# A change to a kernel

A Trainium2 kernel in raw Bass. Each change is traced through the code before it is run; then its result is given, and at the end why.

## The inputs

From the reference program:

~~~python
D_MODEL = 1024
BATCH = 1
SEQ = 1024
DEPTH = 1
N_MIXERS = 2
RMS_EPS = 1e-6
DN_HEAD_DIM = 128
DN_HEADS = D_MODEL // DN_HEAD_DIM
DN_WIDTH = DN_HEADS * DN_HEAD_DIM
DN_CONV = 4
DN_CHUNK = 64
DN_IN = 4 * DN_WIDTH + 2 * DN_HEADS
SWA_HEAD_DIM = 64
SWA_HEADS = D_MODEL // SWA_HEAD_DIM
SWA_KV_HEADS = SWA_HEADS // 8
SWA_GROUP = SWA_HEADS // SWA_KV_HEADS
SWA_QKV = (SWA_HEADS + 2 * SWA_KV_HEADS) * SWA_HEAD_DIM
WINDOW = 128
SWA_BLOCK = WINDOW
NUM_BUCKETS = 32
MAX_DISTANCE = 128
D_FF = 4 * D_MODEL
N_DN_LAYERS = (DEPTH + N_MIXERS - 1) // N_MIXERS
N_SWA_LAYERS = DEPTH // N_MIXERS
CTX_LEN = 256
GRID_W = 64
ATT_HEADS = 8
ATT_KV_HEADS = 2
ATT_GROUP = ATT_HEADS // ATT_KV_HEADS
ATT_HEAD_DIM = 64
ATT_WIDTH = ATT_HEADS * ATT_HEAD_DIM
ATT_KV_WIDTH = ATT_KV_HEADS * ATT_HEAD_DIM
AXIS_DIM = ATT_HEAD_DIM // 2
ROPE_THETA = 10000.0
Q_BLOCK = 128
HG_HEADS = 4
HG_HEAD_DIM = 128
HG_WIDTH = HG_HEADS * HG_HEAD_DIM
MIX_WIDTH = ATT_WIDTH + HG_WIDTH
CHUNK = 64
def setup_inputs(seed=0):
    out = dict(first_inputs(seed))
    for name, value in second_inputs(seed + 1).items():
        if name != "x":
            out[name + "_2"] = value
    return out
def setup_inputs(seed=0):
    import zlib
    import numpy as np
    out = dict(_drawn_inputs(seed))
    spreads = {}
    factors = {'norm_mix': 2.803,
     'norm_mlp': 3.233,
     'norm_final': 2.931,
     'dn_norm_w': 4.665,
     'ctx_2': 8.0,
     'c_ctx_2': 4.302,
     'b_mod_2': 2.704,
     'g_norm1_2': 8.0,
     'g_q_2': 8.0,
     'g_k_2': 8.0,
     'lb_raw_2': 8.0,
     'g_hg_2': 8.0,
     'g_norm2_2': 8.0,
     'g_final_2': 2.732}
    for name, (base, spread) in spreads.items():
        noise = np.random.default_rng([zlib.crc32(name.encode()), seed]).standard_normal(out[name].shape)
        drawn = base * np.exp(spread * noise) if base else spread * noise
        out[name] = __import__('jax').numpy.asarray(drawn.astype(out[name].dtype))
    for name, factor in factors.items():
        out[name] = (out[name] * factor).astype(out[name].dtype)
    return out
~~~

## The kernel

This version passes the check below. Parts that the changes do not touch are left out, as marked.

~~~python
from contextlib import ExitStack
import numpy as np
import concourse.bass as bass
import concourse.mybir as mybir
F32 = mybir.dt.float32
F32R = mybir.dt.float32r
U32 = mybir.dt.uint32
ALU = mybir.AluOpType
ACT = mybir.ActivationFunctionType
AX = mybir.AxisListType
D = 1024
T = 1024
TC = 256
TA = T + TC
KT = 8
H1 = 8
# ... lines 17 to 22 left out
def _par(name, n, at=[0]):
# ... lines 24 to 41 left out
    def up(self, *event):
        self.n += self.step
        assert not event or event not in self.table, event
        self.table[event] = self.n
        return self.sem, self.step
    def at(self, *event):
        return self.sem, self.step if self.known is None else self.known[event]
# ... lines 49 to 69 left out
def mlp_plan(n_ff, ring, group=4):
    plan, done = [], 0
# ... lines 72 to 81 left out
def unit_list():
# ... lines 83 to 101 left out
    units += [("w_out", m, 1024) for m in range(8)]
    return units
UNITS = unit_list()
UNIT = {(name, i): j for j, (name, i, cols) in enumerate(UNITS)}
def mix_steps(on):
    on.mix_tile(0)
    yield None
    on.mix_tile(1)
    yield None
    yield None
    for k in range(KT - 1):
        if 0 < k < KT - 2:
            on.mix_tile(k + 1)
        for part in range(2):
# ... lines 116 to 127 stand in the diff
        j = 4 * h + which
        self.on.unit(j)
        for k in range(KT):
            self.on.piece(j, k, 0)
# ... lines 132 to 134 left out
        self.on.done(j, h, which)
        if which == 3:
            self.ready.add((h, 3))
        else:
            self.taps += [(h, which, t) for t in range(5)]
    def projections(self):
        for h in range(1, H1):
            while self.head < h - 1:
                yield "idle"
            for which in range(4):
# ... lines 145 to 158 stand in the diff
            if step is self:
                self.steps = None
            elif step == "idle":
                return
    def until(self, h, which):
        while (h, which) not in self.ready:
            self.fill()
    def finish(self):
        while self.steps is not None or self.taps:
            self.fill()
class GlaSide:
    def __init__(self, on, steps):
        self.on = on
        self.stage = -1
        self.ready, self.done = set(), set()
        self.steps = steps(self)
# ... lines 175 to 189 left out
        for _ in range(n):
# ... lines 191 to 231 left out
def piece_steps(k, part, ctx):
    n = 3 if ctx else 2
    if 0 < k < KT - 1:
        steps = [(j, i) for i in range(3) for j in range(n)]
    else:
        steps = [(j, i) for j in range(n) for i in range(3)]
# ... lines 238 to 243 left out
class Wide:
    def __init__(self, j0, n_ff, blocks):
        self.j0, self.blocks, self.na = j0, blocks, n_ff
# ... lines 247 to 254 left out
        self.steps = [(v, i) for v in range(2) for i in range(4)] + [(v, i) for v in range(2, n - 2) for i in range(7)]
# ... lines 256 to 271 left out
    def which(self, s, i):
# ... lines 273 to 316 left out
class Kernel:
    def __init__(self, nc, a, out, scratch, known):
        self.nc, self.a, self.out, self.scratch, self.known = nc, a, out, scratch, known
# ... lines 320 to 329 left out
        at, n = PAR[name]
# ... lines 331 to 333 left out
    def put(self, at, shape, dt=F32):
# ... lines 335 to 366 left out
    def memory(self):
# ... lines 368 to 378 left out
        self.b_hi, self.b_lo = (sb([128, KT, T], F32R) for _ in range(2))
# ... lines 380 to 423 left out
        with second:
            with ExitStack() as at:
# ... lines 426 to 442 left out
                a, b, c = (self.raw[(UNIT["win", 14] + i) % RAW] for i in range(3))
                self.prob = [a[:, 0:512], a[:, 512:1024], b[:, 0:512]]
                self.vraw = [c[:, 0:512], c[:, 512:1024], b[:, 512:768]]
            with ExitStack() as gl:
                self.iv = [sb([128, 10, 128], ctx=gl) for _ in range(2)]
                self.B = {n: sb([128, T], ctx=gl) for n in ("hq", "g", "at", "sf", "sb", "sq")}
                self.B |= {n: sb([128, TA], ctx=gl) for n in ("ff0", "ff1", "fb0", "fb1")}
                self.B |= {n: sb([128, TA], ctx=gl) for n in ("kf", "kb")}
                self.qbf, self.kfb = sb([128, 2, T], ctx=gl), sb([128, T], ctx=gl)
                self.B |= {"qb": self.qbf[:, 0, :], "qf": self.qbf[:, 1, :]}
                self.masks = sb([128, 7 * 128], ctx=gl)
                self.small = sb([128, 32], ctx=gl)
                self.s0 = [sb([128, 128], ctx=gl) for _ in range(2)]
# ... lines 456 to 463 stand in the diff
        self.maskl = new("masks_loaded", 16)
        self.xl = [new(f"x{k}_loaded", 16) for k in range(KT)]
        self.wl = [new(f"weights{i}_loaded", 16) for i in range(RAW)]
        self.wlx = new("weights_extra_loaded", 16)
        self.rdl = [new(f"weights_rider{i}_loaded", 16) for i in range(2)]
        self.rtl = new("inner_rider_loaded", 16)
        self.hst = [new(f"inner{i}_stored", 16) for i in range(3)]
        self.tl = [new(f"inner{i}_loaded", 16) for i in range(RING_T)]
        self.wh, self.ww = new("weights_high"), new("weights_low")
        self.gm = new("product_done")
        four = lambda stage: [new(f"{stage}_{e}") for e in ("pe", "act", "dve", "pool")]
        self.n1, self.dn, self.mm1, self.b2 = four("norm1"), four("delta"), four("mlp1"), four("norm2")
        self.aq, self.at, self.gs, self.mm2 = four("qkv"), four("attend"), four("gla"), four("mlp2")
        self.rowst, self.dtl, self.egl = (new(n, 16) for n in ("rows_stored", "decay_loaded", "start_loaded"))
        self.odl = [new(f"delta{i}_stored", 16) for i in range(2)]
        self.pol = [new(f"mixed{i}_loaded", 16) for i in range(3)]
        self.modl = [new(f"mod{i}_loaded", 16) for i in range(2)]
        self.xst, self.ropel = new("x_stored", 16), new("rope_loaded", 16)
        self.stack = [new(f"stack{i}_copied", 16) for i in range(3)]
        self.attst = [new(f"attention{i}_stored", 16) for i in range(4)]
        self.glast, self.outst = new("gla_stored", 16), new("out_stored", 16)
        self.n_w = dict.fromkeys("SVD", 0)
    def sp_weights(self, e, upto):
# ... lines 487 to 497 left out
    def act_weights(self, e, upto):
        while self.n_w["S"] < min(upto, len(UNITS)):
            j = self.n_w["S"]
            cols = UNITS[j][2]
            e.wait_ge(*self.wl[j % RAW].at(j))
            if j >= SPL:
                e.wait_ge(*self.gm.at(j - SPL))
            e.activation(self.whi[j % SPL][:, 0:cols], self.raw[j % RAW][:, 0:cols], ACT.Copy).then_inc(*self.wh.up(j))
            self.n_w["S"] += 1
    def dve_weights(self, e, upto):
        while self.n_w["V"] < min(upto, len(UNITS)):
            j = self.n_w["V"]
            cols = UNITS[j][2]
            e.wait_ge(*self.wh.at(j))
            e.tensor_tensor(self.wlo[j % SPL][:, 0:cols], self.raw[j % RAW][:, 0:cols],
                            self.whi[j % SPL][:, 0:cols].bitcast(F32), ALU.subtract).then_inc(*self.ww.up(j))
            self.n_w["V"] += 1
    def gemm_piece(self, e, ps, j, k, part, hi, lo, w0=0, first=True, last=True):
# ... lines 516 to 536 left out
    def pe_start(self, e):
        P, A, V, G = self.n1
        S = self.psl[3]
        for k in range(KT + 1):
# ... lines 541 to 546 left out
            if k < KT:
# ... lines 548 to 552 left out
                if k == KT - 1:
                    ins.then_inc(*self.gm.up(0))
# ... lines 555 to 564 left out
            if k:
# ... lines 566 to 571 left out
                else:
                    ins.then_inc(*self.gm.up(1))
        self.pe_first(e)
    def pe_first(self, e):
        P, A, V, G = self.dn
        S = self.psl[3]
        ident = self.con("ident")
        flat = lambda ap: ap.rearrange("p a b -> p (a b)")
# ... lines 580 to 583 left out
        for k in range(KT + 1):
            for j in (2, 3):
                i = k - j + 2
                if 0 <= i < KT:
# ... lines 588 to 594 left out
                    if i == KT - 1:
                        ins.then_inc(*self.gm.up(j))
            if k == 3:
                e.wait_ge(*V.at("g4"))
                e.matmul(S[:, 512:576], self.con("triu"), flat(self.g1), start=True, stop=True).then_inc(*P.up("gc"))
            if k == 4:
                e.wait_ge(*V.at("gcum"))
                e.matmul(S[:, 0:64], self.con("sel"), flat(self.gcum), start=True, stop=True).then_inc(*P.up("gs"))
                e.transpose(S[0:64, 640:768], flat(self.gcum), ident).then_inc(*P.up("gr"))
    def act_start(self, e):
        P, A, V, G = self.n1
# ... lines 606 to 628 left out
    def act_first(self, e):
        P, A, V, G = self.dn
        S = self.psl[3]
        bt, gt = self.d["x0"], self.d_gt
        on = ActDelta(self, e)
        def tile(k):
            e.wait_ge(*(self.n1[0].at("k", k) if k < KT - 1 else self.gm.at(1)))
            e.wait_ge(*self.n1[2].at("z", k))
            e.activation(self.b_hi[:, k, :], self.d_nz[k % 3], ACT.Copy).then_inc(*self.n1[1].up("h", k))
# ... lines 638 to 654 left out
        on.tap(0, 0, 0)
# ... lines 656 to 658 left out
        e.activation(self.egc, self.gcum, ACT.Exp).then_inc(*A.up("egc"))
        e.wait_ge(*P.at("gs"))
        e.activation(self.gl.rearrange("p a b -> p (a b)"), S[:, 0:64], ACT.Exp).then_inc(*A.up("gl"))
        e.wait_ge(*P.at("gr"))
# ... lines 663 to 676 stand in the diff
    def dve_start(self, e):
        P, A, V, G = self.n1
        for b in self.d_pad:
            e.memset(b[:, 0:3], 0.0).then_inc(*V.up("pad", b is self.d_pad[1]))
        e.wait_ge(*A.at("wba"))
        e.tensor_tensor(self.d_wc[:, :, 16:32], self.par("wba").rearrange("p (k c) -> p k c", c=16),
                        self.d_wc[:, :, 0:16].bitcast(F32), ALU.subtract).then_inc(*V.up("wba"))
        for k in range(KT):
            e.wait_ge(*A.at("h0", k))
            e.scalar_tensor_tensor(out=self.b_lo[:, k, :], in0=self.d_x[:, k, :], scalar=self.par("norm_mix")[:, k:k + 1],
                                   in1=self.b_hi[:, k, :].bitcast(F32), op0=ALU.mult,
                                   op1=ALU.subtract).then_inc(*V.up("l0", k))
# ... lines 689 to 697 left out
    def dve_first(self, e):
        P, A, V, G = self.dn
        S, gt = self.psl[3], self.d_gt
        flat = lambda ap: ap.rearrange("p a b -> p (a b)")
        t1, t2, t3 = self.g1, self.g2, self.g3
        on = DveDelta(self, e)
# ... lines 704 to 715 left out
        e.tensor_tensor(self.b_lo[:, 0, :], self.d_nz[0], self.b_hi[:, 0, :].bitcast(F32),
                        ALU.subtract).then_inc(*self.n1[2].up("l", 0))
# ... lines 718 to 746 left out
        e.tensor_copy(flat(self.gcum), S[:, 512:576]).then_inc(*V.up("gcum"))
        tile(7)
        on.tap(0, 0, 1)
        on.tap(0, 0, 2)
# ... lines 751 to 765 stand in the diff
        for k in range(1, KT - 1):
            e.wait_ge(*A.at("sq", k))
            if k > 1:
                e.wait_ge(*G.at("acc", k - 1))
            e.tensor_tensor(self.d_acc, self.d_sq[0] if k == 1 else self.d_acc, self.d_sq[k % 2],
                            ALU.add).then_inc(*G.up("acc", k))
        for k in range(1, KT):
            e.wait_ge(*A.at("h", k))
            e.tensor_tensor(self.b_lo[:, k, :], self.d_nz[k % 3], self.b_hi[:, k, :].bitcast(F32),
                            ALU.subtract).then_inc(*G.up("l", k))
    def sp_delta(self, e):
        P, A, V, G = self.dn
# ... lines 778 to 783 stand in the diff
        e.wait_ge(*self.rowst.at("rows"))
        row(0, 0, self.d["dt"], self.dtl)
        row(0, 1, self.d["eg"], self.egl)
        for h in range(H1):
            self.sp_weights(e, 4 * h + 9)
            if h + 1 < H1:
                e.wait_ge(*V.at("lt", h, 1))
                row(h + 1, 0, self.d["dt"], self.dtl)
# ... lines 792 to 801 stand in the diff
        P, A, V, G = self.dn
# ... lines 803 to 814 stand in the diff
                if step is self:
# ... lines 816 to 825 stand in the diff
        ns = range(4 * f, 4 * f + 4)
        D0, D1 = self.psl[2], self.psl[3]
        q, k, v = self.d_set[h % 2]
        d, ident = self.d, self.con("ident")
# ... lines 830 to 908 left out
    def pe_delta_rest(self, e, h, side):
        P, A, V, G = self.dn
# ... lines 911 to 914 left out
        def turn(f):
# ... lines 916 to 919 left out
        for n in range(8):
# ... lines 921 to 944 left out
            if n < 7:
                side.fill(1 if h < H1 - 1 else 0)
        side.fill(6)
        turn(1)
        side.fill(3)
    def act_delta(self, e):
        P, A, V, G = self.dn
# ... lines 952 to 957 stand in the diff
        side.finish()
        for f in range(2):
            self.act_mix_last(e, self.mm1, "dn_out", f, V.at("of", H1 - 1, f))
        for s in self.dn:
            e.wait_ge(*s.end())
    def act_decay(self, e, h):
        P, A, V, G = self.dn
        e.wait_ge(*G.at("dd", h))
        e.activation(self.d["dt"], self.d["dt"], ACT.Exp).then_inc(*A.up("dt", h))
    def act_delta_half(self, e, h, f, side):
        P, A, V, G = self.dn
# ... lines 969 to 1019 left out
        e.activation(self.d_set[h % 2][1][:, hs], D1[:, hs], ACT.Copy, scale=-1.0).then_inc(*A.up("wt", h, f))
        yield
    def act_delta_rest(self, e, h, side):
        P, A, V, G = self.dn
# ... lines 1024 to 1032 left out
        for n in range(8):
# ... lines 1034 to 1036 left out
            if n < 7:
                side.fill(1 if h < H1 - 1 else 0)
            if n == 1 and h + 1 < H1:
                self.act_decay(e, h + 1)
            if n == 3:
                square(0)
            if n == 4:
# ... lines 1044 to 1049 stand in the diff
        P, A, V, G = self.dn
# ... lines 1051 to 1056 stand in the diff
        side.finish()
        for f in range(2):
            self.dve_mix_last(e, self.mm1, "dn_out", f)
        for s in self.dn:
            e.wait_ge(*s.end())
    def dve_delta_half(self, e, h, f, side):
        P, A, V, G = self.dn
# ... lines 1064 to 1071 left out
        e.tensor_tensor(d["at"][:, hs], D0[:, hs], d["dt"][:, hs], ALU.mult).then_inc(*V.up("at", h, f))
# ... lines 1073 to 1125 left out
        P, A, V, G = self.dn
# ... lines 1127 to 1180 left out
    def pool_delta(self, e):
        P, A, V, G = self.dn
# ... lines 1183 to 1195 left out
        def decay(h):
            d3 = d["dt"].rearrange("p (n m) -> p n m", n=8)
            e.wait_ge(*self.dtl.at(h))
            e.tensor_tensor(d3, d3, self.gcum[:, :, h][:, :, None].broadcast_to([128, 8, 128]), ALU.subtract).then_inc(*G.up())
# ... lines 1200 to 1206 left out
        for h in range(H1):
# ... lines 1208 to 1213 left out
            for lv in range(2, 7):
# ... lines 1215 to 1226 left out
                if lv in (4, 5):
                    f = lv - 4
                    hs = slice(512 * f, 512 * f + 512)
                    q = self.d_set[h % 2][0]
                    e.wait_ge(*P.at("qtr", h, f))
                    e.wait_ge(*self.egl.at(h))
                    e.tensor_tensor(q[:, hs], q[:, hs], d["eg"][:, hs], ALU.mult).then_inc(*G.up("qd", h, f))
            if h + 1 < H1:
                decay(h + 1)
# ... lines 1236 to 1241 stand in the diff
        return self.z[0] if u[1] == 5 else self.iv[(u[1] - 10) % 2].rearrange("p a b -> p (a b)")
    def sp_mix(self, e, sig, name, free):
        for k in range(KT - 1):
            for sem in free(k):
# ... lines 1246 to 1271 stand in the diff
        e.wait_ge(*made)
        e.activation(self.b_hi[:, KT - 1, c], self.heads[name][1][:, c], ACT.Copy).then_inc(*sig[1].up("ph", KT - 1, half))
    def dve_mix_last(self, e, sig, name, half):
        c = slice(512 * half, 512 * half + 512)
        e.wait_ge(*sig[1].at("ph", KT - 1, half))
        e.tensor_tensor(self.b_lo[:, KT - 1, c], self.heads[name][1][:, c], self.b_hi[:, KT - 1, c].bitcast(F32),
                        ALU.subtract).then_inc(*sig[2].up("pl", KT - 1, half))
    def sp_project(self, e, m, sig, name, xsrc):
        j0 = UNIT[name, 0]
        e.wait_ge(*sig[2].at("pl", KT - 1, 1))
# ... lines 1282 to 1287 left out
    def pe_project(self, e, m, sig, name, free):
        P, A, V, G = sig
        j0 = UNIT[name, 0]
        if name == "w_out":
            rows(e, self.psl[3], self.st[:, 32:40], self.con("ident")).then_inc(*P.up("rf"))
        for half in range(2):
            c = slice(512 * half, 512 * half + 512)
            e.wait_ge(*V.at("pl", KT - 1, half))
            for i in range(2):
# ... lines 1297 to 1299 left out
                if half:
                    ins.then_inc(*self.gm.up(j0 + i))
        for i in range(2, KT):
# ... lines 1303 to 1309 left out
            ins.then_inc(*self.gm.up(j0 + i))
    def pe_stat(self, e, m, sig, tag):
        P, A, V, G = sig
# ... lines 1313 to 1324 left out
        P, A, V, G = sig
# ... lines 1326 to 1331 left out
        P, A, V, G = sig
# ... lines 1333 to 1337 left out
        P, A, V, G = sig
# ... lines 1339 to 1345 left out
        P, A, V, G = sig
# ... lines 1347 to 1351 left out
        P, A, V, G = sig
# ... lines 1353 to 1356 left out
        P, A, V, G = sig
# ... lines 1358 to 1362 left out
    def act_project(self, e, m, sig, name):
        P, A, V, G = sig
        j0 = UNIT[name, 0]
# ... lines 1366 to 1375 left out
        e.wait_ge(*self.gm.at(j0 + KT - 1))
# ... lines 1377 to 1381 left out
    def dve_plain(self, e, m, sig, k):
        e.wait_ge(*sig[1].at("h", k))
        e.scalar_tensor_tensor(out=self.b_lo[:, k, :], in0=m["x"][:, k, :], scalar=self.par("norm_mlp")[:, k:k + 1],
                               in1=self.b_hi[:, k, :].bitcast(F32), op0=ALU.mult, op1=ALU.subtract).then_inc(*sig[2].up("l", k))
    def dve_project(self, e, m, sig, name):
        P, A, V, G = sig
        j0 = UNIT[name, 0]
        for i in range(KT):
# ... lines 1390 to 1396 left out
            e.wait_ge(*self.gm.at(j0 + i))
            e.tensor_tensor(x, x, ps, ALU.add).then_inc(*V.up("add", i))
# ... lines 1399 to 1413 left out
    def sp_mlp(self, e, sig, n_ff, ring, up, down, beside=None):
# ... lines 1415 to 1430 left out
    def pe_mlp(self, e, m, sig, n_ff, ring, up, down, beside=None):
        P, A, V, G = sig
        gated = up == "gu"
        slots = self.mlp_slots(n_ff, ring, gated)
        j0 = UNIT[up, 0]
# ... lines 1436 to 1439 left out
        if gated:
# ... lines 1441 to 1449 left out
            for k in range(1, KT):
                e.wait_ge(*V.at("l", k))
                for part in range(2):
                    for i in range(2):
                        ins = self.gemm_piece(e, self.psl[i], j0 + i, k, part, self.b_hi, self.b_lo)
                        if k == KT - 1 and part == 1:
                            ins.then_inc(*self.gm.up(j0 + i))
        else:
            for i in range(2):
# ... lines 1459 to 1464 left out
                ins.then_inc(*self.gm.up(j0 + i))
# ... lines 1466 to 1479 left out
        for kind, f, n in mlp_plan(n_ff, ring):
            if kind == "up":
                if f >= (1 if gated else 2):
                    for _ in range(2 if gated else 1):
# ... lines 1484 to 1488 left out
                        ins.then_inc(*self.gm.up(j))
# ... lines 1490 to 1494 left out
            for i in range(8):
# ... lines 1496 to 1508 left out
                if i % 2:
                    ins.then_inc(*self.gm.up(j))
                    j += 1
                else:
                    ins.then_inc(*self.gm.up("even", j))
# ... lines 1514 to 1520 left out
    def act_mlp(self, e, m, sig, n_ff, ring, up, down, shift=None, beside=None):
        P, A, V, G = sig
        gated = up == "gu"
        j0 = UNIT[up, 0]
# ... lines 1525 to 1530 left out
        else:
            for f, c in enumerate(HALVES):
                e.wait_ge(*V.at("z", 0, f))
                e.activation(self.b_hi[:, 0, c], m["sq"][0][:, c], ACT.Identity, bias=shift[:, 0:1]).then_inc(*A.up("h", 0, f))
            for k in range(1, KT):
                e.wait_ge(*V.at("z", k))
                e.activation(self.b_hi[:, k, :], m["sq"][k % 2], ACT.Identity, bias=shift[:, k:k + 1]).then_inc(*A.up("h", k))
# ... lines 1538 to 1540 left out
        for kind, f, n in mlp_plan(n_ff, ring):
            if kind == "up":
# ... lines 1543 to 1553 left out
                if gated:
                    e.wait_ge(*self.gm.at(ja))
# ... lines 1556 to 1567 left out
                if f >= ring:
                    e.wait_ge(*self.gm.at(last_unit[group[f - ring]]))
# ... lines 1570 to 1603 left out
        P, A, V, G = sig
# ... lines 1605 to 1624 left out
    def dve_mlp(self, e, m, sig, n_ff, ring, up, down, wcol, shift=None, gate=None, beside=None):
        P, A, V, G = sig
        gated = up == "gu"
        j0 = UNIT[up, 0]
# ... lines 1629 to 1638 left out
        before = {}
        for kind, f, n in mlp_plan(n_ff, ring):
            if kind == "up":
# ... lines 1642 to 1652 left out
                if gated:
                    e.wait_ge(*A.at("act", f))
                    e.wait_ge(*self.gm.at(ja + 1))
                    e.tensor_tensor(b, b, self.psl[self.slot_of(n_ff, ring, gated, f, True)], ALU.mult).then_inc(*V.up("mul", f))
                else:
                    e.wait_ge(*self.gm.at(ja))
# ... lines 1659 to 1664 left out
                e.tensor_tensor(m["ulo"][:, r, :], b, m["uhi"][:, r, :].bitcast(F32), ALU.subtract).then_inc(*V.up("ul", f))
                if beside:
                    next(beside, None)
            else:
                for i in range(8):
                    if i % 2 == 0:
                        self.dve_weights(e, j + 3)
                        j += 1
                        e.wait_ge(*self.gm.at("even", j - 1))
                    else:
                        e.wait_ge(*self.gm.at(j - 1))
# ... lines 1676 to 1689 left out
        V = self.mm1[2]
# ... lines 1691 to 1702 left out
        P, A, V, G = self.mm1
# ... lines 1704 to 1715 left out
        for _ in range(7):
# ... lines 1717 to 1720 left out
        for _ in range(4):
# ... lines 1722 to 1725 left out
        P, A, V, G = self.mm1
# ... lines 1727 to 1740 left out
        for _ in range(5):
# ... lines 1742 to 1746 left out
        for _ in range(2):
# ... lines 1748 to 1754 left out
        P, A, V, G = self.mm1
# ... lines 1756 to 1807 left out
        for _ in range(8):
# ... lines 1809 to 1812 left out
        for _ in range(2):
# ... lines 1814 to 1836 left out
        P, A, V, G = self.b2
        ident = self.con("ident")
        j4, j0 = UNIT["win", 4], UNIT["win", 0]
# ... lines 1840 to 1859 left out
        P, A, V, G = self.b2
# ... lines 1861 to 1878 left out
        P, A, V, G = self.b2
# ... lines 1880 to 1905 left out
        side = GlaSide(on, attention_projections)
# ... lines 1907 to 1931 left out
        P, A, V, G = self.aq
# ... lines 1933 to 1954 left out
        side = PeSide(self, e, self.aq)
        side.free = [("ev", ("win", 4), 0), ("ev", ("win", 4), 0), ("ev", ("win", 0), 0)]
        self.qkv_order(side, lambda n, side: self.pe_qkv_chain(e, n, side))
    def pe_qkv_chain(self, e, n, side):
        P, A, V, G = self.aq
# ... lines 1960 to 1989 left out
        P, A, V, G = self.aq
# ... lines 1991 to 2000 left out
        P, A, V, G = self.aq
# ... lines 2002 to 2035 left out
        P, A, V, G = self.aq
# ... lines 2037 to 2077 left out
        P, A, V, G = self.aq
# ... lines 2079 to 2096 left out
        P, A, V, G = self.at
# ... lines 2098 to 2110 left out
    def pe_attend(self, e):
        P, A, V, G = self.at
# ... lines 2113 to 2133 left out
        def turn(i):
# ... lines 2135 to 2174 left out
        P, A, V, G = self.at
# ... lines 2176 to 2197 left out
        P, A, V, G = self.at
# ... lines 2199 to 2257 left out
        P, A, V, G = self.at
# ... lines 2259 to 2279 left out
        part, blocks, (step, two), inner = one.ap
# ... lines 2281 to 2286 left out
        V = self.gs[2]
        self.after_attend(e)
        e.dma_start(self.masks, self.a["masks"]).then_inc(*self.maskl.up("gla"))
        j0 = UNIT["win", 14]
# ... lines 2291 to 2301 left out
    def pe_gla(self, e):
        P, A, V, G = self.gs
        side = self.gla_side(PeSide(self, e, self.gs))
        D0, D1 = self.psl[2], self.psl[3]
        B, ident = self.B, self.con("ident")
# ... lines 2307 to 2371 left out
        P, A, V, G = self.gs
        i = u[1] - 6
        part, h = i // 4, i % 4
# ... lines 2375 to 2378 left out
        if part in (2, 3):
# ... lines 2380 to 2395 left out
    def act_gla(self, e):
        P, A, V, G = self.gs
        side = self.gla_side(ActSide(self, e, self.gs, self.gla_into))
        D0, D1 = self.psl[2], self.psl[3]
        B, small = self.B, self.small
# ... lines 2401 to 2435 left out
        P, A, V, G = self.gs
# ... lines 2437 to 2462 left out
        e.tensor_tensor(qv[:, :, a], qv[:, :, a], fq, ALU.mult).then_inc(*sig.up("up", h, lv))
# ... lines 2464 to 2466 left out
    def dve_gla(self, e):
        P, A, V, G = self.gs
        side = self.gla_side(DveSide(self, e))
        D0, D1 = self.psl[2], self.psl[3]
        B, small, s0 = self.B, self.small, self.s0
# ... lines 2472 to 2543 left out
                e.tensor_tensor(o[:, c], o[:, c], D0[:, c], ALU.mult).then_inc(*V.up("on", h, i))
# ... lines 2545 to 2551 left out
    def pool_gla(self, e):
        P, A, V, G = self.gs
        B = self.B
# ... lines 2555 to 2590 left out
    def sp_wide(self, e, w):
        P, A, V, G = self.mm2
# ... lines 2593 to 2615 left out
        for s, (v, i) in enumerate(w.steps):
# ... lines 2617 to 2642 left out
            for n in range(7 * len(w.blocks)):
                if w.t_free(n) == (v, i):
# ... lines 2645 to 2649 left out
                    e.dma_start(w.t_slot(n).bitcast(F32),
                                self.scratch[3][product, :, w.place[pairs[0]]:w.place[pairs[0]] + len(pairs), :]).then_inc(*self.tl[n % RING_T].up(n))
    def pe_wide(self, e, w):
        P, A, V, G = self.mm2
# ... lines 2654 to 2741 left out
    def act_wide_high(self, e, w, s):
        P, A, V, G = self.mm2
# ... lines 2744 to 2746 left out
        if s < 6:
            e.wait_ge(*self.gm.at(w.j0 - SPL + s // 2))
        else:
            e.wait_ge(*P.at("st", *w.steps[s - 6]))
# ... lines 2751 to 2756 left out
    def dve_wide_low(self, e, w, s):
        P, A, V, G = self.mm2
# ... lines 2759 to 2762 left out
        e.tensor_tensor(lo, w.weight(*w.steps[s]), hi.bitcast(F32), ALU.subtract).then_inc(*V.up("wlo", s))
    def act_wide(self, e, w):
        P, A, V, G = self.mm2
# ... lines 2766 to 2862 left out
    def dve_wide(self, e, w):
        P, A, V, G = self.mm2
        jw = UNIT["w_out", 0]
        mod = self.mod
        e.tensor_tensor(self.st[:, 40:44], mod[:, 28:32, 0], mod[:, 24:28, 0], ALU.subtract).then_inc(*V.up("shift"))
        for i in range(KT):
            if i:
                self.dve_weights(e, jw + i + 3)
            e.wait_ge(*self.xl[i].at("w_out"))
# ... lines 2872 to 2879 left out
            e.wait_ge(*self.gm.at(jw + i))
# ... lines 2881 to 2894 left out
        def plain(k, f):
            b = self.wide_plain(w, k, f)
            e.wait_ge(*A.at("xh", k, f))
            e.scalar_tensor_tensor(out=b[:, 512:1024], in0=self.x2[:, k, HALVES[f]], scalar=mod[:, 24 + k, 0:1],
                                   in1=b[:, 0:512].bitcast(F32), op0=ALU.add, op1=ALU.subtract).then_inc(*V.up("xs", k, f))
# ... lines 2900 to 2919 left out
        for k in range(4):
            t = self.wide_raw(1, k)
            e.tensor_tensor(t, self.x2[:, k, 512:1024], t, ALU.subtract).then_inc(*V.up("xr", 1, k))
# ... lines 2923 to 2941 left out
        for s in range(8, len(w.steps)):
# ... lines 2943 to 2950 left out
            if piece:
# ... lines 2952 to 2954 left out
                e.tensor_tensor(b[:, 512:1024], w.source(p, PIECES7[n]), b[:, 0:512].bitcast(F32),
                                ALU.subtract).then_inc(*V.up("tlo", p, n))
    def dve_wide_add(self, e, w, t, i):
        P, A, V, G = self.mm2
# ... lines 2959 to 2971 left out
        P, A, V, G = self.mm2
# ... lines 2973 to 2988 left out
            e.tensor_tensor(out, kept, bank, ALU.add).then_inc(*V.up("add" + name, v))
# ... lines 2990 to 2995 left out
    def pool_wide(self, e, w):
        P, A, V, G = self.mm2
# ... lines 2998 to 3003 left out
        def s3(v):
            e.tensor_tensor(w.quad(v, "21"), w.quad(v, "11"), w.quad(v, "21"), ALU.subtract).then_inc(*G.up("S3", v))
        def s2(v):
            e.wait_ge(*V.at("wlo", w.index[v, 1]))
            e.tensor_tensor(w.weight(v, 2), w.weight(v, 1), w.quad(v, "11"), ALU.subtract).then_inc(*G.up("S2", v))
        def s4(v):
            e.wait_ge(*V.at("wlo", w.index[v, 2]))
            e.tensor_tensor(w.weight(v, 3), w.quad(v, "12"), w.weight(v, 2), ALU.subtract).then_inc(*G.up("S4", v))
# ... lines 3012 to 3019 left out
        for k in range(4):
            e.wait_ge(*V.at("xr", 1, k))
            e.tensor_tensor(z(k, 1), z(k + 4, 1), z(k, 1), ALU.subtract).then_inc(*G.up("xr", 4, k))
# ... lines 3023 to 3025 left out
        for k in range(4):
            e.wait_ge(*V.at("xl", 1, k))
            e.tensor_tensor(t(k), z(k + 4, 1), t(k), ALU.subtract).then_inc(*G.up("xr", 2, k))
        s2(2)
        s4(2)
        for k in range(4):
            e.wait_ge(*V.at("xl", 2, k))
            e.tensor_tensor(t(k), z(k + 4, 0), t(k), ALU.subtract).then_inc(*G.up("xr", 6, k))
        def hidden(p):
# ... lines 3035 to 3038 left out
            e.tensor_tensor(tq[0], u["12"], u["11"], ALU.subtract).then_inc(*G.up("t", p, 1))
            e.tensor_tensor(tq[2], u["22"], u["12"], ALU.subtract).then_inc(*G.up("t", p, 4))
            e.wait_ge(*G.at("t", p, 1))
            e.tensor_tensor(tq[1], u["22"], tq[0], ALU.subtract).then_inc(*G.up("t", p, 2))
            e.wait_ge(*G.at("t", p, 2))
            e.tensor_tensor(tq[3], u["21"], tq[1], ALU.subtract).then_inc(*G.up("t", p, 6))
# ... lines 3045 to 3069 left out
        V = self.mm2[2]
# ... lines 3071 to 3077 left out
        P, A, V, G = self.mm2
# ... lines 3079 to 3082 left out
        P, A, V, G = self.mm2
# ... lines 3084 to 3087 left out
        P, A, V, G = self.mm2
# ... lines 3089 to 3146 left out
    def pool_program(self, e):
# ... lines 3148 to 3150 left out
        for k in range(1, KT):
            e.wait_ge(*self.mm1[1].at("sq", "c", k))
            if k > 1:
                e.wait_ge(*self.mm1[3].at("acc", "c", k - 1))
            e.tensor_tensor(self.c_acc, self.c_sq[0] if k == 1 else self.c_acc, self.c_sq[k % 2],
                            ALU.add).then_inc(*self.mm1[3].up("acc", "c", k))
        self.pool_stat2(e, self.m1, self.mm1)
# ... lines 3158 to 3164 left out
            block.tensor(self.tensor_program)
            block.vector(self.vector_program)
            block.scalar(self.scalar_program)
            block.gpsimd(self.pool_program)
        self.ctx.close()
# ... lines 3170 to 3175 stand in the diff
        if k == 0 and part == 0:
            self.e.wait_ge(*self.k.dn[1].at("ev", 4 * H1 - 2 + i))
        self.k.pe_mix(self.e, self.k.mm1, "dn_out", i, k, part)
    def unit(self, j):
        self.e.wait_ge(*self.k.ww.at(j))
        if j >= 2:
            self.e.wait_ge(*self.k.dn[1].at("ev", j - 2))
    def piece(self, j, k, part):
# ... lines 3184 to 3189 stand in the diff
        pass
# ... lines 3191 to 3196 stand in the diff
        pass
    def unit(self, j):
        self.k.act_weights(self.e, j + 3)
    def piece(self, j, k, part):
        pass
    def done(self, j, h, which):
        k, e = self.k, self.e
        P, A, V, G = k.dn
        e.wait_ge(*k.gm.at(j))
        if which == 3:
            if h >= 2:
                e.wait_ge(*V.at("of", h - 2, 1))
            e.activation(k.d_z[h % 2], k.psl[j % 2], ACT.Silu).then_inc(*A.up("ev", j))
            return
        c = 3 * h + which
        e.wait_ge(*(V.at("tap", c - 2, 3) if c >= 2 else k.n1[2].at("pad", True)))
        e.activation(k.d_pad[c % 2][:, 3:T + 3], k.psl[j % 2], ACT.Copy).then_inc(*A.up("ev", j))
    def tap(self, h, which, t):
        k, e = self.k, self.e
        P, A, V, G = k.dn
        c = 3 * h + which
        dst = k.d_set[h % 2][which]
        if t == 0:
            cw = k.par("conv")[:, (which * 8 + h) * 4:(which * 8 + h) * 4 + 4]
            e.wait_ge(*(V.at("scale", which) if c < 2 else A.at("ev", 4 * h + which)))
            if h >= 2:
                e.wait_ge(*(P.at("o", h - 2, 7) if which < 2 else k.odl[h % 2].at(h - 2)))
            e.activation(dst, k.d_pad[c % 2][:, 0:T], ACT.Copy, scale=cw[:, 0:1]).then_inc(*A.up("tap", c))
        elif t == 4:
            e.wait_ge(*V.at("tap", c, 3))
            e.activation(dst, dst, ACT.Silu).then_inc(*A.up("silu", h, which))
# ... lines 3228 to 3233 stand in the diff
        pass
    def unit(self, j):
        self.k.dve_weights(self.e, j + 3)
    def piece(self, j, k, part):
        pass
    def done(self, j, h, which):
        pass
    def tap(self, h, which, t):
        k, e = self.k, self.e
        P, A, V, G = k.dn
        c = 3 * h + which
        dst = k.d_set[h % 2][which]
        if 1 <= t <= 3:
            cw = k.par("conv")[:, (which * 8 + h) * 4:(which * 8 + h) * 4 + 4]
            e.wait_ge(*(A.at("tap", c) if t == 1 else V.at("tap", c, t - 1)))
            e.scalar_tensor_tensor(out=dst, in0=k.d_pad[c % 2][:, t:t + T], scalar=cw[:, t:t + 1], in1=dst,
                                   op0=ALU.mult, op1=ALU.add).then_inc(*V.up("tap", c, t))
class SpSide:
# ... lines 3252 to 3258 left out
    def turn(self, u, j):
# ... lines 3260 to 3262 left out
class PeSide:
    def __init__(self, k, e, sig):
        self.k, self.e, self.sig = k, e, sig
        self.free = [None, None, None]
        self.bank = [k.ps[:, 0:512], k.ps[:, 512:1024], k.ps[:, 1024:1024 + TC]]
    def mix_tile(self, k):
        pass
    def mix_piece(self, i, k, part):
        if k == 0 and part == 0:
            for p in ((0, 1), (2,))[i]:
                self.e.wait_ge(*self.sig[1].at(*self.free[p]))
        self.k.pe_mix(self.e, self.k.mm2, "w_out", i, k, part)
    def unit(self, u):
        self.e.wait_ge(*self.k.ww.at(UNIT[u]))
    def piece(self, u, k, part):
# ... lines 3278 to 3280 left out
        for p, i, last in piece_steps(k, part, ctx):
# ... lines 3282 to 3285 left out
            if last:
                ins.then_inc(*(s.gm.up(j) if p == (2 if ctx else 1) else self.sig[0].up("pc", u, p)))
                self.free[p] = ("ev", u, p)
    def turn(self, u, j):
# ... lines 3290 to 3300 left out
class ActSide:
    def __init__(self, k, e, sig, into):
        self.k, self.e, self.sig, self.into = k, e, sig, into
    def mix_tile(self, k):
        self.k.act_mix(self.e, self.k.mm2, "w_out", k)
    def mix_piece(self, i, k, part):
        pass
    def unit(self, u):
        self.k.act_weights(self.e, UNIT[u] + 3)
    def piece(self, u, k, part):
        s, e = self.k, self.e
        ctx = with_context(u)
        for p, i, last in piece_steps(k, part, ctx):
            if last:
                e.wait_ge(*(s.gm.at(UNIT[u]) if p == (2 if ctx else 1) else self.sig[0].at("pc", u, p)))
# ... lines 3316 to 3318 left out
    def turn(self, u, j):
        pass
    def turned(self, u):
# ... lines 3322 to 3324 left out
        for j in range(3):
            n = min(4, 10 - 4 * j)
            if u == ("win", 5):
                if j == 0:
                    e.wait_ge(*s.ww.at(UNIT["win", 14] + 1))
# ... lines 3330 to 3333 left out
class DveSide:
    def __init__(self, k, e):
        self.k, self.e = k, e
    def mix_tile(self, k):
        self.k.dve_mix(self.e, self.k.mm2, "w_out", k)
    def mix_piece(self, i, k, part):
        pass
# ... lines 3341 to 3344 left out
    def turn(self, u, j):
# ... lines 3346 to 3359 left out
        part = w[128 * f:128 * (f + n)].reshape(n, 128, m // 256, 2, 128).transpose(2, 1, 3, 0, 4).reshape(m // 256, 128, 256 * n)
# ... lines 3361 to 3407 left out
        at, n = PAR[name]
# ... lines 3409 to 3436 left out
        "dn_out": tiles(f["dn_w_out"][0])[0],
        "up": tiles(f["mlp_w_up"][0])[0],
# ... lines 3439 to 3443 left out
        "w_out": tiles(f["w_out_2"][0])[0],
# ... lines 3445 to 3455 left out
SCRATCH = 3
def build(make, arrays):
    known = {}
    for _ in range(2):
# ... lines 3460 to 3462 left out
        scratch = [nc.dram_tensor(f"scratch{i}", [128, KT, T], F32).ap() for i in range(SCRATCH)]
        scratch.append(nc.dram_tensor("inner2", [7, 128, FF2 // 2, 1024], F32).ap())
# ... lines 3465 to 3476 left out
~~~

## The check

Each version is built for the chip and then run in the instruction-level simulator with its race detector on. The run must end, and the outputs must be finite and agree with the reference within bounds. A version can fail by a data race, a semaphore race, a deadlock, NaN or inf, wrong values, a read of memory that it has not written, or a refusal by the build. The simulator fills memory that was never written with NaN and refuses most reads of bytes that still belong to an earlier tile.

## Change 1, to the kernel above

~~~diff
--- before.py
+++ after.py
@@ -116,12 +116,28 @@
             for i in range(2):
                 on.mix_piece(i, k, part)
                 yield None
+def mix_ahead(on):
+    on.mix_start()
+    for i in range(2):
+        for k in range(2):
+            for part in range(2):
+                on.mix_piece(i, k, part)
+                yield None
+        on.mix_tile(2 + i)
+    for k in range(2, KT - 1):
+        if k + 2 < KT - 1:
+            on.mix_tile(k + 2)
+        for part in range(2):
+            for i in range(2):
+                on.mix_piece(i, k, part)
+                yield None
 class DeltaSide:
     def __init__(self, on):
         self.on = on
         self.head = -1
         self.mixing = False
-        self.taps = [(0, 2, t) for t in range(1, 5)]
+        self.taps = [None, None, (0, 2, 4)]
+        self.given = 0
         self.ready = {(0, 0), (0, 1), (0, 3)}
         self.steps = self.projections()
     def project(self, h, which):
@@ -145,14 +161,21 @@
                 yield from self.project(h, which)
         while not self.mixing:
             yield "idle"
-        yield from mix_steps(self.on)
+        yield from mix_ahead(self.on)
+    def ahead(self, n):
+        for _ in range(n):
+            next(self.steps)
+        self.given = n
     def fill(self, n=1):
         for _ in range(n):
-            if self.taps:
-                h, which, t = self.taps.pop(0)
-                self.on.tap(h, which, t)
-                if t == 4:
-                    self.ready.add((h, which))
+            tap = self.taps.pop(0) if self.taps else None
+            if tap:
+                self.on.tap(*tap)
+                if tap[2] == 4:
+                    self.ready.add(tap[0:2])
+            if self.given:
+                self.given -= 1
+                continue
             if self.steps is None:
                 return
             step = next(self.steps, self)
@@ -456,8 +479,10 @@
         self.x2 = sb([128, KT, T], side="right")
         self.wide_memory()
         flat = self.iv[0].rearrange("p a b -> p (a b)")
-        self.heads = {"dn_out": (self.d_set[0], self.d_set[(H1 - 1) % 2][2]),
-                      "w_out": ([b[:, 0:T] for b in (flat, self.B["ff0"], self.B["fb0"])], self.B["qf"])}
+        pads, old = [b[:, 0:T] for b in self.d_pad], self.d_set[(H1 - 2) % 2]
+        three = [b[:, 0:T] for b in (flat, self.B["ff0"], self.B["fb0"])]
+        self.heads = {"dn_out": (pads + old[0:2] + pads + old[2:3], self.d_set[(H1 - 1) % 2][2]),
+                      "w_out": ([three[k % 3] for k in range(KT - 1)], self.B["qf"])}
     def signals(self):
         new = lambda name, step=1: Signal(self, name, step)
         self.const, self.parl = new("const_loaded", 16), new("params_loaded", 16)
@@ -663,14 +688,14 @@
         e.activation(self.d_rows[0:64, 0, :], S[0:64, 640:768], ACT.Copy)
         e.activation(self.d_rows[0:64, 1, :], S[0:64, 640:768], ACT.Exp).then_inc(*A.up("rows"))
         on.tap(0, 1, 0)
+        self.act_weights(e, 5)
         e.wait_ge(*V.at("g5"))
         e.activation(self.kdf, self.g2, ACT.Exp).then_inc(*A.up("kdf"))
-        self.act_weights(e, 5)
+        on.done(2, 0, 2)
         e.activation(self.beta, gt[:, :, 0:8], ACT.Sigmoid).then_inc(*A.up("beta"))
         on.tap(0, 0, 4)
+        on.tap(0, 2, 0)
         on.tap(0, 1, 4)
-        on.done(2, 0, 2)
-        on.tap(0, 2, 0)
         on.done(3, 0, 3)
         e.wait_ge(*V.at("dd"))
         e.activation(self.d["dt"], self.d["dt"], ACT.Exp).then_inc(*A.up("dt", 0))
@@ -751,15 +776,18 @@
         on.tap(0, 0, 3)
         e.wait_ge(*A.at("gl"))
         e.tensor_tensor(flat(t2), S[:, 0:64], flat(self.gcum), ALU.subtract).then_inc(*V.up("g5"))
+        self.dve_weights(e, 5)
         on.tap(0, 1, 1)
         on.tap(0, 1, 2)
         on.tap(0, 1, 3)
-        self.dve_weights(e, 5)
         d3 = self.d["dt"].rearrange("p (n m) -> p n m", n=8)
         e.wait_ge(*self.dtl.at(0))
         e.tensor_tensor(d3, d3, self.gcum[:, :, 0][:, :, None].broadcast_to([128, 8, 128]), ALU.subtract).then_inc(*V.up())
         e.wait_ge(*V.last())
         e.tensor_tensor(d3, d3, self.each(self.con("later")), ALU.add).then_inc(*V.up("dd"))
+        on.tap(0, 2, 1)
+        on.tap(0, 2, 2)
+        on.tap(0, 2, 3)
     def pool_start(self, e):
         P, A, V, G = self.n1
         e.memset(self.d["t"], 0.0).then_inc(*self.dn[3].up("t0"))
@@ -778,6 +806,9 @@
         def row(h, which, to, sig):
             src = self.scratch[1][0:64].rearrange("(n h) k t -> n h k t", h=8)[:, h, which, 0:128]
             e.dma_start(to.rearrange("p (n t) -> p n t", n=8), src[None].broadcast_to([128, 8, 128])).then_inc(*sig.up(h))
+        def mixed(k):
+            e.wait_ge(*self.odl[k % 2].at(k))
+            e.dma_start(self.heads["dn_out"][0][k], self.scratch[0][:, k, :]).then_inc(*self.pol[k % 3].up("dn_out", k))
         self.sp_weights(e, 7)
         e.wait_ge(*A.at("rows"))
         e.dma_start(self.scratch[1][0:64, 0:2, 0:128], self.d_rows[0:64]).then_inc(*self.rowst.up("rows"))
@@ -792,10 +823,19 @@
                 self.sp_weights(e, min(4 * h + 11, 4 * H1 + 3))
                 e.wait_ge(*G.at("qd", h, 1))
                 row(h + 1, 1, self.d["eg"], self.egl)
+                if h == H1 - 2:
+                    for k in range(2):
+                        e.wait_ge(*V.at("tap", 3 * (H1 - 1) + 1 + k, 3))
+                        mixed(k)
+                    e.wait_ge(*P.at("o", h, 7))
+                    mixed(2)
+                    mixed(3)
                 e.wait_ge(*V.at("of", h, 1))
                 e.dma_start(self.scratch[0][:, h, :], self.d_set[h % 2][2]).then_inc(*self.odl[h % 2].up(h))
-        stored = lambda k: [self.odl[k % 2].at(k)]
-        self.sp_mix(e, self.mm1, "dn_out", lambda k: stored(k) + [P.at("o", H1 - 2, 7) if k < 2 else self.odl[0].at(H1 - 2)])
+        for k in range(2):
+            e.wait_ge(*self.mm1[3].at("pl", k))
+            mixed(4 + k)
+        mixed(6)
         for s in self.dn:
             e.wait_ge(*s.end())
     def pe_delta(self, e):
@@ -803,12 +843,15 @@
         side = DeltaSide(PeDelta(self, e))
         for h in range(H1):
             side.head = h
+            if h == 0:
+                side.ahead(8)
             side.until(h, 1)
             self.delta_halves(side, h, [self.pe_delta_half(e, h, f, side) for f in range(2)])
             self.pe_delta_rest(e, h, side)
         side.finish()
     def delta_halves(self, side, h, halves):
         turn = 0
+        side.mixing = h == H1 - 1
         while halves:
             for f, g in enumerate(list(halves)):
                 step = next(g, self)
@@ -816,10 +859,9 @@
                     halves.remove(g)
                 elif h < H1 - 1:
                     side.fill(1 if step is None else step)
-                elif turn < 5 or turn % 3 == (0 if f else 2):
+                elif turn < 5 or f and turn % 3 == 0:
                     side.fill(1)
             turn += 1
-            side.mixing = h == H1 - 1 and turn >= 3
     def pe_delta_half(self, e, h, f, side):
         P, A, V, G = self.dn
         hs = slice(512 * f, 512 * f + 512)
@@ -952,6 +994,8 @@
         side = DeltaSide(ActDelta(self, e))
         for h in range(H1):
             side.head = h
+            if h == 0:
+                side.ahead(8)
             side.until(h, 1)
             self.delta_halves(side, h, [self.act_delta_half(e, h, f, side) for f in range(2)])
             self.act_delta_rest(e, h, side)
@@ -1044,6 +1088,11 @@
                 root(0)
         square(1)
         root(1)
+        if h == H1 - 2:
+            for k in range(2):
+                e.wait_ge(*self.mm1[0].at("used", k))
+                e.wait_ge(*self.pol[k].at("dn_out", k))
+                e.activation(self.b_hi[:, k, :], self.heads["dn_out"][0][k], ACT.Copy).then_inc(*self.mm1[1].up("ph", k))
         side.fill(6)
         side.fill(3)
     def dve_delta(self, e):
@@ -1051,6 +1100,8 @@
         side = DeltaSide(DveDelta(self, e))
         for h in range(H1):
             side.head = h
+            if h == 0:
+                side.ahead(8)
             side.until(h, 1)
             self.delta_halves(side, h, [self.dve_delta_half(e, h, f, side) for f in range(2)])
             self.dve_delta_rest(e, h, side)
@@ -1236,6 +1287,11 @@
                 for f in range(2):
                     e.wait_ge(*P.at("v", h, 4 * f + 3))
                     one(h + 1, f)
+            if h == H1 - 2:
+                for k in range(2):
+                    e.wait_ge(*self.mm1[1].at("ph", k))
+                    e.tensor_tensor(self.b_lo[:, k, :], self.heads["dn_out"][0][k], self.b_hi[:, k, :].bitcast(F32),
+                                    ALU.subtract).then_inc(*self.mm1[3].up("pl", k))
         for s in self.dn:
             e.wait_ge(*s.end())
     def tokens_of(self, u):
@@ -1246,26 +1302,26 @@
                 e.wait_ge(*sem)
             if k >= 3:
                 e.wait_ge(*sig[2].at("pl", k - 3))
-            e.dma_start(self.heads[name][0][k % 3], self.scratch[0][:, k, :]).then_inc(*self.pol[k % 3].up(name, k))
+            e.dma_start(self.heads[name][0][k], self.scratch[0][:, k, :]).then_inc(*self.pol[k % 3].up(name, k))
     def pe_mix(self, e, sig, name, i, k, part):
         j = UNIT[name, 0] + i
         if k == 0 and part == 0:
             e.wait_ge(*self.ww.at(j))
         if i == 0 and part == 0:
-            e.wait_ge(*sig[2].at("pl", k))
+            e.wait_ge(*sig[3 if name == "dn_out" and k < 2 else 2].at("pl", k))
         self.gemm_piece(e, self.psl[i], j, k, part, self.b_hi, self.b_lo)
     def act_mix(self, e, sig, name, k):
-        j0 = UNIT[name, 0]
-        if k == 0:
-            self.act_weights(e, j0 + 3)
-            e.wait_ge(*self.gm.at(j0 - 1))
+        if k == 0 and name == "w_out":
+            self.act_weights(e, UNIT[name, 0] + 3)
+        if k == 0 or k == 2 and name == "dn_out":
+            e.wait_ge(*self.gm.at(UNIT[name, 0] - 1))
         e.wait_ge(*self.pol[k % 3].at(name, k))
-        e.activation(self.b_hi[:, k, :], self.heads[name][0][k % 3], ACT.Copy).then_inc(*sig[1].up("ph", k))
+        e.activation(self.b_hi[:, k, :], self.heads[name][0][k], ACT.Copy).then_inc(*sig[1].up("ph", k))
     def dve_mix(self, e, sig, name, k):
         if k == 0:
             self.dve_weights(e, UNIT[name, 0] + 3)
         e.wait_ge(*sig[1].at("ph", k))
-        e.tensor_tensor(self.b_lo[:, k, :], self.heads[name][0][k % 3], self.b_hi[:, k, :].bitcast(F32),
+        e.tensor_tensor(self.b_lo[:, k, :], self.heads[name][0][k], self.b_hi[:, k, :].bitcast(F32),
                         ALU.subtract).then_inc(*sig[2].up("pl", k))
     def act_mix_last(self, e, sig, name, half, made):
         c = slice(512 * half, 512 * half + 512)
@@ -3170,6 +3226,8 @@
 class PeDelta:
     def __init__(self, k, e):
         self.k, self.e = k, e
+    def mix_start(self):
+        pass
     def mix_tile(self, k):
         pass
     def mix_piece(self, i, k, part):
@@ -3184,6 +3242,8 @@
         ins = self.k.gemm_piece(self.e, self.k.psl[j % 2], j, k, part, self.k.b_hi, self.k.b_lo)
         if k == KT - 1 and part == 1:
             ins.then_inc(*self.k.gm.up(j))
+        if j == 4 * H1 - 1 and k < 2 and part == 1:
+            ins.then_inc(*self.k.mm1[0].up("used", k))
     def done(self, j, h, which):
         pass
     def tap(self, h, which, t):
@@ -3191,6 +3251,8 @@
 class ActDelta:
     def __init__(self, k, e):
         self.k, self.e = k, e
+    def mix_start(self):
+        self.k.act_weights(self.e, UNIT["dn_out", 0] + 3)
     def mix_tile(self, k):
         self.k.act_mix(self.e, self.k.mm1, "dn_out", k)
     def mix_piece(self, i, k, part):
@@ -3228,6 +3290,8 @@
 class DveDelta:
     def __init__(self, k, e):
         self.k, self.e = k, e
+    def mix_start(self):
+        self.k.dve_weights(self.e, UNIT["dn_out", 0] + 3)
     def mix_tile(self, k):
         self.k.dve_mix(self.e, self.k.mm1, "dn_out", k)
     def mix_piece(self, i, k, part):
~~~

### Trace

1. Hunks in order.
- `mix_ahead`, `DeltaSide`: new side-work order, `taps = [None, None, (0, 2, 4)]`, `ahead(8)` with `given`.
- `heads["dn_out"]`: seven entries, pad0, pad1, `d_set[0][0]`, `d_set[0][1]`, pad0, pad1, `d_set[0][2]`; `w_out` is expanded to `three[k % 3]`.
- `act_first`, `dve_first`: head 0's v taps 1 to 3 move into the start; `act_weights(5)` and `dve_weights(5)` move earlier.
- `sp_delta`: `mixed(k)` loads on `pol[k % 3]`; `sp_mix` is no longer called for `dn_out`.
- The three delta loops call `ahead(8)`; `delta_halves` sets `mixing` at entry.
- `act_delta_rest`, `pool_delta`: head 6 writes `b_hi` and `b_lo` tiles 0 and 1, signals `ph` and G `pl`.
- `pe_mix`, `act_mix`, `dve_mix`: new waits and indices. `PeDelta.piece` gives `used`; three `mix_start` methods appear.

2. `DeltaSide`. `ahead(8)` advances the generator eight times, then eight fills each skip a step through `self.given -= 1; continue`. The total of steps after those fills is therefore unchanged. The two `None` entries are popped and skipped by `if tap:`. Then (0, 2, 4) runs and marks (0, 2) ready. `mix_ahead` gives i=0 on k=0,1, tile 2, i=1 on k=0,1, tile 3, then k=2..6 with tiles 4, 5, 6 issued at k=2, 3, 4. Every tile from 2 to 6 is made once, before its pieces in program order.

3. Start of the delta phase: can the moved lines wait in a circle? ACT `done(2, 0, 2)` waits `gm.at(2)` and, since c=2, `V.at("tap", 0, 3)`. DVE issues `on.tap(0, 0, 3)` before its wait on `gl`, and ACT has already issued `gl`. ACT then issues `tap(0, 2, 0)` behind `ev` 2. ACT's `tap(0, 1, 4)` needs V tap (1, 3), and DVE reaches that tap before its wait on `dtl`. The rows feeding `dtl` come from ACT `rows`, issued before all this. DVE's new `tap(0, 2, 1)` waits A `tap` 2. No circle is seen. For unit 4, `ahead` asks for weights up to 7, and `sp_weights(e, 7)` has issued those loads before the rows wait.

4. Buffers of the early loads. For h=6 and k=0, `V.at("tap", 22, 3)` covers the last DVE read of pad 22 % 2 = 0. ACT's read at t=0 precedes through `A.at("tap", c)`. For k=1, tap 23 covers pad1. `mixed(2)` and `mixed(3)` overwrite head 6's q and k after `P.at("o", 6, 7)`, which is the event the removed lambda used for these two buffers. `mixed(4)` overwrites pad0 after G `pl` 0, which follows `ph` 0, so both readers are done. `mixed(5)` does the same on pad1 with `pl` 1. `mixed(6)` waits `odl[0].at(6)`, the completed store from that buffer. The data side of the loads closes.

5. `b_hi` and `b_lo` tiles 0 and 1. Unit 31 is the last projection, and `if j == 4 * H1 - 1 and k < 2 and part == 1` signals `used` on its last piece of tile k. Matmuls complete in program order per the Trainium skill's tensor engine page, so units 28 to 30 are finished with the tile too. ACT waits `used`, and Pool waits `ph`. Tiles 2 and later are held by `k == 2 and name == "dn_out"`, which waits `gm.at(UNIT[name, 0] - 1)`, unit 31. PE then waits `sig[3]` for k<2 and `sig[2]` otherwise. These match the writers. Pool's `tensor_tensor` has only SBUF operands, so it touches no PSUM.

6. Does ACT block too early at head 6? It waits `used` 1 before its last nine fills, and SP needs V tap (23, 3) before `mixed(1)`. If project yields 16 times per unit and a head has 64 steps, nine remaining means 55 done: unit 31's pieces up to k=3, and v tap 3 by about fill 53. The fill counts and yields are in lines left out, so this cannot be settled, though the arithmetic fits.

7. Now the semaphores of the loads. `pol` has three members, each counting 16 per load. Members: `pol[0]` for k=0, 3, 6; `pol[1]` for 1, 4; `pol[2]` for 2, 5. So `at("dn_out", 0)` is some base b plus 16, and load 3 raises the same semaphore to b+32. The removed `sp_mix` path had `if k >= 3: e.wait_ge(*sig[2].at("pl", k - 3))`, which meant load k-3 was waited for and consumed before load k was issued. What does the new path have between load 0 and load 3?

8. SP's stream at h=6: wait tap 22, wait `odl[0].at(0)`, load 0; wait tap 23, wait `odl[1].at(1)`, load 1; wait `P.at("o", 6, 7)`; wait `odl[0].at(2)`, load 2; wait `odl[1].at(3)`, load 3. None of those waits concerns load 0. The only consumer of load 0's increment is ACT's `e.wait_ge(*self.pol[k].at("dn_out", k))` with k=0. It stands after `square(1)` and `root(1)` of head 6, and nothing PE did for o (6, 7) is shown to depend on it. That ACT wait is met by 16 increments on `pol[0]`, while loads 0 and 3 may both be in flight.

9. Does a common issuing queue make this safe? The Trainium skill's DMA page says completion is not FIFO per issuing engine, and warns that two DMAs in flight sharing one semaphore can let the wait for the first pass on partial increments of the second. So +16 can be made of some engines of load 0 and some of load 3. ACT could then read a pad0 that has not fully landed. The later wait does not help, as it belongs to tile 3.

10. The other pairs. `mixed(4)` waits G `pl` 0. That implies ACT passed `pol[0]`, but ACT's wait on `pol[1]` for load 1 comes after `ph` 0 and `used` 1. Load 4 can be issued with load 1's increments unobserved. `mixed(5)` waits G `pl` 1, while `pol[2].at("dn_out", 2)` is first waited in `mix_tile(2)`, later in ACT's stream. Load 2 is therefore unordered with load 5. Three pairs lost the order that `pl` k-3 gave and have no other.

11. `w_out` is unaffected: it still goes through `sp_mix` with the `k - 3` wait, and its list repeats with period 3, matching the semaphores.

12. Weighing. Buffer reuse and the tile handovers close. The hang question of step 6 rests on omitted counts and fits. The `pol` sharing is visible in printed lines and exists on every schedule as a missing order. The earliest is `pol[0]`, where load 3's increments can meet ACT's wait for load 0. The forecast is a semaphore race; the remaining doubt is whether the detector treats loads of one queue as ordered.

Verdict before the run: it fails with a semaphore race (chance of passing: 20 in 100).

### Result

The version failed with a semaphore race.

~~~text
SemaphoreRace: Activation (I-23690) waits for semaphore $171 mixed0_loaded >= 16, which can be met by SP (I-221) (incremented it to 16) and also by SP (I-229) (incremented it to 32): on hardware the wait may pass after either.
~~~

## Trying a fix

Steps 7 to 10 found this fault: semaphore $171, mixed0_loaded, is `pol[0]`; 16 belongs to load 0 (I-221), 32 to load 3 (I-229), and I-23690 is ACT's wait. Seven separate members mend all three pairs, without a wait that would delay the early loads.

~~~diff
--- before.py
+++ after.py
@@ -502,5 +502,5 @@
         self.rowst, self.dtl, self.egl = (new(n, 16) for n in ("rows_stored", "decay_loaded", "start_loaded"))
         self.odl = [new(f"delta{i}_stored", 16) for i in range(2)]
-        self.pol = [new(f"mixed{i}_loaded", 16) for i in range(3)]
+        self.pol = [new(f"mixed{i}_loaded", 16) for i in range(KT - 1)]
         self.modl = [new(f"mod{i}_loaded", 16) for i in range(2)]
         self.xst, self.ropel = new("x_stored", 16), new("rope_loaded", 16)
@@ -809,5 +809,5 @@
         def mixed(k):
             e.wait_ge(*self.odl[k % 2].at(k))
-            e.dma_start(self.heads["dn_out"][0][k], self.scratch[0][:, k, :]).then_inc(*self.pol[k % 3].up("dn_out", k))
+            e.dma_start(self.heads["dn_out"][0][k], self.scratch[0][:, k, :]).then_inc(*self.pol[k].up("dn_out", k))
         self.sp_weights(e, 7)
         e.wait_ge(*A.at("rows"))
@@ -1316,5 +1316,5 @@
         if k == 0 or k == 2 and name == "dn_out":
             e.wait_ge(*self.gm.at(UNIT[name, 0] - 1))
-        e.wait_ge(*self.pol[k % 3].at(name, k))
+        e.wait_ge(*self.pol[k if name == "dn_out" else k % 3].at(name, k))
         e.activation(self.b_hi[:, k, :], self.heads[name][0][k], ACT.Copy).then_inc(*sig[1].up("ph", k))
     def dve_mix(self, e, sig, name, k):
~~~

Each `dn_out` load now raises a semaphore that no other `dn_out` load touches. `w_out` keeps `k % 3` and its `pl` waits, and its loads come long after ACT's waits on the first three. Four more semaphores are taken; number 171 of 256 suggests room, though the total is not printed. A hang or a second race in head 6, hidden until now by this one, remains the larger doubt, since the fill counts rest on omitted lines. Chance of passing: 80 in 100.

The patched version passed the check.

The pass confirms that one semaphore per `dn_out` load closes the race, and that neither a hang nor a second race shows in the simulated program; the patched version was not run on a chip. It is a cure: no wait is added and the early loads keep their overlap, at the price of four more semaphores. The edits were only run together.

## Why change 1 failed

The rule comes from the message and from the Trainium skill's DMA page: two loads in flight on one semaphore can fill a wait before the first has landed. Before the change, `sp_mix` held load k behind `sig[2].at("pl", k - 3)`, which follows ACT's wait for load k - 3. A chip could read stale parts of pad0 (not run).

The trace in hindsight. The forecast was right, by the true cause. Steps 7 to 9 decided it, and they hold. The unordered pairs of step 10 recount as three, 0/3, 1/4 and 2/5, and the patched version separates all of them. Step 6 rested on left-out lines and an assumed 16 yields per unit; the later pass shows no hang in the simulated program. The doubt in step 12, whether loads of one queue count as ordered, is settled: both increments named come from SP and the checker objects.

To carry over. When DMAs are issued earlier or a wait between them is dropped, list those that share each completion semaphore. For each pair where some wait asks for the earlier one without the later, find what proves that the earlier one has completed, or that the wait for it has passed, before the later one is issued; where nothing does, give them separate semaphores or add such a wait.
